# A change to a kernel

A Trainium2 kernel in raw Bass. Each change is traced through the code before it is run; then its result is given, and at the end why.

## The inputs

From the reference program:

~~~python
D_MODEL = 1024
BATCH = 1
SEQ = 256
DEPTH = 2
D_FF = 2816
EPS = 1e-6
Q_BLOCK = 128
NEG_INF = -1e30
MLA_HEADS = 8
MLA_NOPE_DIM = 64
MLA_ROPE_DIM = 32
MLA_V_DIM = 64
MLA_Q_RANK = 256
MLA_KV_RANK = 128
ROPE_BASE = 10000.0
DIFF_HEADS = 8
DIFF_HEAD_DIM = 32
POOL_WINDOWS = (2, 4, 8, 16)
POOL_GROUP = 128
POOL_WIDTH = POOL_GROUP * len(POOL_WINDOWS)
N_BRANCH = 3
BRANCH_WIDTH = 512
DIFF_QK = DIFF_HEADS * 2 * DIFF_HEAD_DIM
DIFF_V = DIFF_HEADS * 2 * DIFF_HEAD_DIM
GATE_WIDTH = N_BRANCH * D_MODEL
IN_SPLITS = (MLA_Q_RANK, MLA_KV_RANK, MLA_ROPE_DIM, DIFF_QK, DIFF_QK, DIFF_V, POOL_WIDTH, GATE_WIDTH)
IN_WIDTH = sum(IN_SPLITS)
SB_HEADS = 8
SB_HEAD_DIM = D_MODEL // SB_HEADS
SB_WIDTH = SB_HEADS * SB_HEAD_DIM
SB_BLOCK = 128
S5_WIDTH = D_MODEL // 2
S5_GROUP = 16
S5_GROUPS = S5_WIDTH // S5_GROUP
S5_STATE = 64
S5_DT_MIN = 1e-3
S5_DT_MAX = 1e-1
EVEN_IN = 4 * SB_WIDTH + 2 * S5_WIDTH
EVEN_MIX = SB_WIDTH + S5_WIDTH
GLA_HEADS = 4
GLA_KEY = D_MODEL // 2
def setup_inputs(seed=0):
    out = dict(first_inputs(seed))
    for name, value in second_inputs(seed + 1).items():
        if name != "x":
            out[name + "_2"] = value
    return out
def setup_inputs(seed=0):
    import zlib
    import numpy as np
    out = dict(_drawn_inputs(seed))
    spreads = {}
    factors = {'ffn1_norm': 3.031,
     'mla_q_norm': 8.0,
     'mla_kv_norm': 8.0,
     'pool_b': 5.53,
     'sb_q_norm_g_2': 8.0,
     'sb_k_norm_g_2': 8.0,
     's5_lambda_re_2': 64.0,
     's5_lambda_im_2': 32.856,
     's5_log_dt_2': 35.016,
     's5_b_re_2': 45.296,
     's5_b_im_2': 46.92,
     's5_c_re_2': 46.624,
     's5_c_im_2': 46.128,
     's5_b_glu_2': 25.773,
     'gla_o_norm_g_2': 17.35}
    for name, (base, spread) in spreads.items():
        noise = np.random.default_rng([zlib.crc32(name.encode()), seed]).standard_normal(out[name].shape)
        drawn = base * np.exp(spread * noise) if base else spread * noise
        out[name] = __import__('jax').numpy.asarray(drawn.astype(out[name].dtype))
    for name, factor in factors.items():
        out[name] = (out[name] * factor).astype(out[name].dtype)
    return out
~~~

## The kernel

This version passes the check below. Parts that the changes do not touch are left out, as marked.

~~~python
from contextlib import ExitStack
from itertools import accumulate
import numpy as np
import concourse.bass as bass
from concourse import mybir
ALU = mybir.AluOpType
ACT = mybir.ActivationFunctionType
AX = mybir.AxisListType
F32 = mybir.dt.float32
F32R = mybir.dt.float32r
I32 = mybir.dt.int32
P = 128
SEQ = 256
D = 1024
DT = D // P
# ... lines 16 to 19 left out
SLOT = 2048
# ... lines 21 to 25 left out
FC = 2 * P
FF_STEPS = D_FF // FC
HEADS = 8
NOPE, ROPE, VD = 64, 32, 64
QK = NOPE + ROPE
MLA_SCALE = QK ** -0.5
DH = 32
DIFF_SCALE = DH ** -0.5
# ... lines 34 to 36 left out
BR = 512
T_TRI, T_CAUSAL, T_STRICT, T_CHUNK = 0, 128, 512, 640
T_SEG, T_CNT, T_INVF, T_SIGN = 768, 1024, 1088, 1089
T_TIME, T_IDENT, T_WIDTH = 1090, 1346, 1474
V_N1, V_NM, V_N2, V_QN, V_KVN, V_SUB = 0, 8, 16, 24, 26, 27
# ... lines 42 to 44 left out
S_CQ, S_CKV, S_DQ, S_UQ, S_UKV, S_DK, S_DV, S_POOL, S_GATE = 0, 1, 2, 4, 5, 6, 8, 10, 12
S_BRANCH, S_OUT, MIX_SLOTS = 24, 30, 34
# ... lines 47 to 66 stand in the diff
TABLE_STEPS = (7, 8, 9)
TABLE_SLOTS = [3 * s + 2 for s in TABLE_STEPS]
LINE, ROOM = 8, 128
def below(rows):
    return (LINE - rows // 4) % ROOM
THREE, SQUARE, FULL, ENTRY = -64, 64, 0, 32
# ... lines 73 to 79 stand in the diff
ODD_AT = [below(FULL if G_V <= n < G_OUT else THREE) for n in range(ODD_SLOTS)]
FIRST_AT, APART_AT, LAST_AT = ffn_at((3, 6)), ffn_at(()), ffn_at(TABLE_SLOTS + [TABLE_SLOTS[1] + 1])
AT = (FIRST_AT + MIX_AT + APART_AT + (APART_AT + MIX_AT + APART_AT) * (DEPTH - 2) + APART_AT + MIX_AT + LAST_AT
# ... lines 83 to 87 left out
    def __init__(self, sem, base=0):
        self.sem, self.base = sem, base
    def __call__(self, count):
        return self.sem, self.base + count
class Core:
    def __init__(self, nc, ctx, weights):
# ... lines 94 to 100 left out
        self.tab = sb("table", [P, T_WIDTH])
        self.constants = sb("constants", [P, 2])
        self.eps, self.quarter = self.constants[:, 0:1], self.constants[:, 1:2]
        self.wh = sb("w_high", [P, RING, SLOT + ROOM], F32R)
        self.wl = sb("w_low", [P, RING, SLOT + ROOM], F32R)
        self.rstd = sb("rstd", [P, SEQ + 2])
        self.h = sb("resid", [P, DT, SEQ])
        self.x = sb("x", [P, 2, DT, SEQ], F32R)
        self.xh, self.xl = self.x[:, 0], self.x[:, 1]
        with ExitStack() as inner:
            self.parts = inner.enter_context(nc.sbuf_tensor("sum_parts", [P, 2, SEQ], F32R))
# ... lines 112 to 115 left out
        self.ones = sb("ones", [P, 5, P])
# ... lines 117 to 119 left out
        self.ps = ctx.enter_context(nc.psum_tensor("ps", [P, 8, 512], F32))
        self.landed = [self.sem(f"landed{j}") for j in range(RING)]
        self.hi_made, self.lo_made, self.done = self.sem("hi_made"), self.sem("lo_made"), self.sem("bank_filled")
        self.resid_done, self.sq_made, self.sum_made, self.mean_made, self.root_made, self.rstd_made = (
            self.sem(s) for s in ("resid_done", "sq_made", "sum_made", "mean_made", "root_made", "rstd_made"))
# ... lines 125 to 128 left out
        self.narrow = {}
# ... lines 130 to 133 left out
    def bank(self, b, width=512):
        return self.ps[:, b, 0:width]
    def halves(self, b):
        return self.ps[:, b, :].rearrange("p (a t) -> p a t", a=2)
# ... lines 138 to 159 left out
    def scale(self, n):
        return self.rstd[:, 0:SEQ].unsqueeze(1).to_broadcast([P, n, SEQ])
    def scale_column(self, t):
        return self.rstd[:, SEQ + t:SEQ + t + 1]
    def made(self, n):
        return PAIR_PARTS if n < 2 else PAIR_PARTS + THIRD_PARTS + n - 2
# ... lines 166 to 179 left out
    def split_low(self, dve, n):
# ... lines 181 to 187 left out
        gained, gain, f = self.narrow[n]
# ... lines 189 to 194 left out
        return self.narrow[n][2] if n in self.narrow and self.narrow[n][2] else SIZES[n]
# ... lines 196 to 198 left out
    def weights_at(self, n, kt, width):
        return (self.slot(w, n)[:, 0:kt * width].rearrange("p (k n) -> p k n", k=kt) for w in (self.wh, self.wl))
def exact3(pe, out, ah, al, bh, bl, start, stop):
    pe.matmul(out, ah, bh, start=start, stop=False, skip_group_check=True)
    pe.matmul(out, ah, bl, start=False, stop=False, skip_group_check=True)
    return pe.matmul(out, al, bh, start=False, stop=stop, skip_group_check=True)
# ... lines 205 to 207 left out
def four_columns(pe, out, w, x):
    for half in range(2):
        for q in range(4):
            k = 4 * half + q
            mm = pe.matmul(out[QUAD * q:QUAD * q + QUAD, :], w[:, k, :], x[:, k, :], start=(half == 0), stop=(half == 1),
                           skip_group_check=True)
    return mm
# ... lines 215 to 217 left out
        for n, bank in enumerate(banks):
# ... lines 219 to 226 left out
def project(c, pe, bank, n, kt, norm=None, tokens=False, width=FC, copies=None, midway={}):
    wh, wl = c.weights_at(n, kt, width)
# ... lines 229 to 237 left out
        xh, xl = (c.xh, c.xl) if copies is None or k >= COPIED else (copies[:, 0], copies[:, 1])
# ... lines 239 to 249 left out
def values_half(c, pe, banks, n, half, between=None):
    wh, wl = c.weights_at(n, DT // 2, 2 * FC)
    pe.wait_ge(c.lo_made, c.made(n))
    for i, bank in enumerate(banks):
# ... lines 254 to 264 left out
B_SUM, COPIED = 3, 1
class Norm:
    def __init__(self, c, i, gain, fed, tokens=None, bank=B_SUM):
        self.c, self.gain, self.fed, self.spare, self.bank = c, gain, fed, c.rt, bank
        self.turned = None if tokens is None else Tally(c.column_made, tokens)
        self.x_high, self.x_low = (Tally(s, 4 * (i - 1) + PIECES) for s in (c.xh_made, c.xl_made))
        self.squared = Tally(c.sq_made, 4 * i)
        self.summed, self.averaged = Tally(c.sum_made, i), Tally(c.mean_made, i)
# ... lines 273 to 311 left out
    def mean(self, pe):
        self.average(pe).then_inc(self.c.mean_made, 1)
# ... lines 314 to 322 left out
    def columns(self, dve):
        c = self.c
        for t in range(2):
            f = slice(t * P, (t + 1) * P)
            ins = dve.tensor_tensor_reduce(self.spare[:, f], c.rstd[:, f], c.tab[:, T_IDENT:T_IDENT + P], 1.0, 0.0, ALU.mult,
                                           ALU.add, c.rstd[:, SEQ + t:SEQ + t + 1])
        ins.then_inc(c.column_made, 1)
# ... lines 330 to 346 left out
    def mean(self, pe):
        pe.wait_ge(self.share_made, 1)
        super().mean(pe)
# ... lines 350 to 363 left out
    def mean(self, pe):
        c, e = self.c, self.e
        pe.wait_ge(e.sum_made, 1)
        pe.matmul(c.bank(B_SUM + 1, SEQ), c.ones[:, 0, :], e.sq[:, 2, :], start=True, stop=True).then_inc(c.mean_made, 1)
# ... lines 368 to 378 left out
    def columns(self, dve):
        c, e = self.c, self.e
        for t in range(2):
            f = slice(t * P, (t + 1) * P)
            ins = dve.tensor_tensor_reduce(e.mix[:, f], e.mix[:, f], c.tab[:, T_IDENT:T_IDENT + P], 1.0, 0.0, ALU.mult,
                                           ALU.add, e.turn[:, t:t + 1])
        c.dve_link(ins)
        dve.scalar_tensor_tensor(out=e.turn[:, 2:4], in0=e.turn[:, 0:2], scalar=EPS, in1=e.turn[:, 0:2], op0=ALU.mult,
                                 op1=ALU.mult)
        dve.reciprocal(c.rstd[:, SEQ:SEQ + 2], e.turn[:, 0:2]).then_inc(c.column_made, 1)
# ... lines 389 to 406 left out
        self.c, self.b, self.base, self.units = c, b, base, units
        self.norm, self.next, self.before, self.aside = norm, following, before, aside
# ... lines 409 to 411 left out
        self.filled = Tally(c.done, units)
    def scalar(self, act):
        c, b, base = self.c, self.b, self.base
# ... lines 415 to 448 left out
        c, b, base = self.c, self.b, self.base
        scale = c.scale(2)
# ... lines 451 to 499 left out
        c, b, base = self.c, self.b, self.base
# ... lines 501 to 546 left out
        c, b, base = self.c, self.b, self.base
# ... lines 548 to 572 left out
        c, b, base = self.c, self.b, self.base
        scale = c.scale(2)
# ... lines 575 to 614 left out
        c, b, base = self.c, self.b, self.base
# ... lines 616 to 678 left out
    for part in PI_PARTS:
        ln(dve.scalar_tensor_tensor(out=ang, in0=turns, scalar=-part, in1=ang, op0=ALU.mult, op1=ALU.add))
    ln(dve.tensor_scalar(ang, ang, PI_LOW, -PI_LOW, ALU.min, ALU.max))
class Setup(Nothing):
    def __init__(self, c, ctx, x, first, table, pos, vectors):
        self.c, self.x, self.first, self.table, self.pos, self.vectors, self.norm = c, x, first, table, pos, vectors, None
# ... lines 685 to 689 left out
        self.rows, self.weights = self.room[:, :, 0, :], self.room[:, :, 1:3, :]
# ... lines 691 to 700 left out
    def pair_high(self, act, b, which=slice(0, 2)):
        c = self.c
        act.activation(self.pair(c.wh, b, which), self.weights[:, b, which, :], ACT.Copy).then_inc(c.hi_made, 1)
    def pair_low(self, dve, b, which=slice(0, 2)):
# ... lines 705 to 725 left out
    def sync(self, sp):
# ... lines 727 to 731 left out
        for b, s in enumerate((self.half_in, c.landed[2])):
            half = slice(b * SLOT // 2, (b + 1) * SLOT // 2)
# ... lines 734 to 820 left out
            act.activation(c.sin[:, :], self.ang[:, :], ACT.Sin).then_inc(self.sines_made, 1)
            act.activation(c.cos[:, :], self.turns[:, :], ACT.Sin).then_inc(self.sines_made, 1)
# ... lines 823 to 830 stand in the diff
         + [(n, 0, "resid") for n in range(S_OUT, MIX_SLOTS)])
def unit_of(n, part=0):
    return next(u for u, x in enumerate(UNITS) if x[:2] == (n, part))
FIRST_KV, FIRST_PAIRED, FIRST_BRANCH = unit_of(S_UKV), unit_of(S_DK), unit_of(S_BRANCH)
def unit_bank(u):
    if FIRST_KV <= u < FIRST_KV + 3:
        return B_S + 1 + u - FIRST_KV
    if u == FIRST_KV + 3:
# ... lines 839 to 855 stand in the diff
    merged_low=4, x_copied=1)
class MixerBuffers:
    def __init__(self, c, ctx):
        sb = lambda n, shape, dt=F32: ctx.enter_context(c.nc.sbuf_tensor(f"mix_{n}", shape, dt))
        self.arena = sb("arena", [P, 10, SEQ])
        self.kr = sb("k_rope", [P, SEQ])
        self.q, self.k, self.v = sb("q", [P, HEADS, SEQ]), sb("k", [P, HEADS, SEQ]), sb("v", [P, 2, HEADS * VD])
        self.dq, self.dk, self.dv = sb("dq", [P, 4, SEQ]), sb("dk", [P, 4, SEQ]), sb("dv", [P, 2, BR])
        self.pp = sb("pool_in", [P, 4, PAD + SEQ])
        self.sc, self.pr = sb("scores", [P, 2, 3 * P]), sb("probs", [P, 2, 3 * P])
        self.bias = sb("bias", [P, 2, 3 * P])
        self.pt = sb("probs_t", [P, 2, 3 * P])
        self.mx, self.nm, self.rs, self.rr = (sb(n, [P, 4]) for n in ("max", "neg_max", "row_sum", "inv_sum"))
# ... lines 869 to 876 left out
class Mixer:
    def __init__(self, c, m, l, base, units, norm, following):
# ... lines 879 to 886 stand in the diff
        return self.m.bias[:, 0, 0:QUAD]
    def half_spread(self):
        return self.m.bias[:, 1, 0:P]
    def diff_root(self):
        return self.m.arena[:, 0, :]
    def gate(self, b, i):
# ... lines 893 to 898 stand in the diff
        c, m, t = self.c, self.m, self.t
        flat = m.arena[:, :, :].rearrange("p a t -> p (a t)")
        pa, pb = (flat[:, i * 4 * (PAD + SEQ):(i + 1) * 4 * (PAD + SEQ)].rearrange("p (g t) -> p g t", g=4)
                  for i in range(2))
        pool.wait_ge(*self.norm.x_low(4))
# ... lines 904 to 910 stand in the diff
            pool.tensor_scalar(m.bias[:, h % 2, :], c.dist[:, :], -SLOPES[h] / DIFF_SCALE, None,
                               ALU.mult).then_inc(t["bias_made"].sem, 1)
        make_bias(0)
        make_bias(1)
        pool.wait_ge(*t["q_roped"](1))
# ... lines 916 to 918 left out
        pool.wait_ge(*t["read_d"](emptied(unit_of(S_POOL + 1))))
# ... lines 920 to 925 left out
        for h in range(2, HEADS):
            make_bias(h)
# ... lines 928 to 934 stand in the diff
            c.split_high(act, base + n + RING)
        def evac(u):
            n, part, _ = UNITS[u]
            bank = unit_bank(u)
            act.wait_ge(*self.filled(u))
# ... lines 940 to 949 left out
            ins.then_inc(t["read_a"].sem, 1)
        def tanh(n):
            act.wait_ge(*t["read_d"](emptied(unit_of(n))))
            act.activation(self.gate_of(n), self.gate_of(n), ACT.Tanh, scale=0.5).then_inc(t["gated"].sem, 1)
        def exps(a):
            maps, scale = (1, MLA_SCALE) if a < HEADS else (2, DIFF_SCALE)
            act.wait_ge(*t["max_made"](a + 1))
            if a:
                act.wait_ge(*t["turned"](a))
            for mm in range(maps):
                for j, cols in enumerate((slice(0, P), slice(P, 3 * P))):
                    i = 2 * mm + j
                    ins = act.activation(m.pr[:, mm, cols], m.sc[:, mm, cols], ACT.Exp, bias=m.nm[:, i:i + 1], scale=scale,
                                         accum_out=m.rs[:, i:i + 1])
            ins.then_inc(t["exped"].sem, 1)
        def copy_turned(a):
            act.wait_ge(*t["turned"](a + 1))
            if a >= 2:
                act.wait_ge(*t["pv_done"](a - 1))
            act.activation(m.pt[:, a % 2, :], c.bank(B_T, 3 * P), ACT.Copy).then_inc(t["turned_copied"].sem, 1)
        def diff_square(p):
            act.wait_ge(*t["o_read"](HEADS // 2 + p + 1))
            act.activation(m.dq[:, p, :], od[:, p, :], ACT.Square).then_inc(t["d_sq"].sem, 1)
        def out_high(p):
            act.wait_ge(*t["pv_done"](2 * p + 2))
# ... lines 975 to 993 stand in the diff
        for p in range(4):
            evac(unit_of(S_UKV, p))
        after(S_UQ)
# ... lines 997 to 999 left out
        act.wait_ge(*self.norm.turned(1))
# ... lines 1001 to 1020 left out
        def merged_high(i):
            act.wait_ge(*t["merged"](i + 5))
            o = m.yh[:, 2 * i:2 * i + 2, :] if i < 2 else m.ph[:, 2 * i - 4:2 * i - 2, :]
            act.activation(o, self.merged(i), ACT.Copy).then_inc(t["merged_high"].sem, 1)
        for n in range(S_BRANCH, S_OUT):
            if n == S_BRANCH:
                act.preload_act_table(ACT.Sqrt)
                act.wait_ge(*t["d_step"](2))
                act.activation(self.diff_root(), c.bank(B_SUMS, SEQ), ACT.Sqrt, bias=c.eps[:, 0:1], scale=1.0 / (2 * DH)).then_inc(t["d_step"].sem, 1)
# ... lines 1030 to 1033 left out
            if n == S_BRANCH + 1:
                act.wait_ge(*t["d_step"](6))
                act.activation(m.yh[:, 4:8, :], m.dk[:, :, :], ACT.Copy).then_inc(t["d_step"].sem, 1)
# ... lines 1037 to 1041 left out
            self.next.square(act, b)
        after(MIX_SLOTS - 1)
# ... lines 1044 to 1050 stand in the diff
                  for i in range(2))
        cqh, cql, kvh, kvl = m.yh[:, 4:6], m.yl[:, 4:6], m.yh[:, 6:7], m.yl[:, 6:7]
        od = m.v[:, :, :].rearrange("p t (a n) -> p (t a) n", n=SEQ)
        def after(n):
            c.split_low(dve, base + n + RING)
        def evac(n):
# ... lines 1057 to 1069 stand in the diff
            elif n >= S_GATE:
                o = self.gate_of(n)
            else:
                i = 2 * (n - S_POOL)
                o = m.pp[:, i:i + 2, PAD:]
            dve.tensor_tensor(o, ps, c.scale(2), ALU.mult).then_inc(t["read_d"].sem, 1)
        def turned(r, rc, x, cos, sin):
            swap = [(i + ROPE // 2) % ROPE for i in range(ROPE)]
            ln(dve.stream_shuffle(r, x, swap))
            ln(dve.tensor_tensor(rc, x, cos, ALU.mult))
            ln(dve.tensor_tensor(r, r, sin, ALU.mult))
# ... lines 1081 to 1098 left out
        def normalise(a):
            diff = a >= HEADS
            pr, rr = m.pr, m.rr
# ... lines 1102 to 1118 left out
        def take_out(a):
# ... lines 1120 to 1122 left out
            if a < HEADS:
                dve.wait_ge(*t["o_high"](p + 1))
                dve.tensor_tensor(m.yl[:, p, :], c.bank(B_O, SEQ), m.yh[:, p, :].bitcast(F32),
                                  ALU.subtract).then_inc(t["o_read"].sem, 1)
            else:
                dve.wait_ge(*t["pv_done"](a + 1))
                dve.tensor_copy(od[:, p - HEADS // 2, :], c.bank(B_O, SEQ)).then_inc(t["o_read"].sem, 1)
        def halves():
            sums, spread, ones = self.half_sums(), self.half_spread(), m.bias[:, 0, QUAD:QUAD + 2]
            for i in range(2):
                rows = slice(P // 2 * i, P // 2 * i + P // 2)
                for x in range(2):
                    dve.memset(sums[rows, QUAD // 2 * x:QUAD // 2 * x + QUAD // 2], float(i == x))
            firsts = c.tab[:, T_IDENT:T_IDENT + P].rearrange("p (g two i) -> p two i g", two=2, i=QUAD // 2)[:, :, 0, :]
            ln(dve.tensor_reduce(ones, firsts, AX.X, ALU.add))
            dve.tensor_copy(spread.rearrange("p (two f) -> p two f", two=2),
                            ones.unsqueeze(2).to_broadcast([P, 2, P // 2])).then_inc(t["d_step"].sem, 1)
        def pool_average(g):
            s = (pa, pb)[g % 2]
            dve.wait_ge(*t["pool_step"](4))
            ln(dve.tensor_tensor(s[:, g, PAD:2 * PAD], s[:, g, PAD:2 * PAD], c.tab[:, T_CNT + PAD * g:T_CNT + PAD * g + PAD],
# ... lines 1144 to 1192 stand in the diff
        after(S_UKV)
        dve.wait_ge(*t["lam_exp"](1))
        ln(dve.tensor_tensor(m.nlam[:, :], m.lam_s[:, 1:2], m.lam_s[:, 0:1], ALU.subtract))
        dve.tensor_tensor(m.nlam[:, :], m.nlam[:, :], V[:, V_INIT:V_INIT + 1], ALU.subtract).then_inc(t["lam_made"].sem, 1)
# ... lines 1197 to 1224 left out
        for n in range(S_BRANCH, S_OUT):
            b, half = BRANCH_ORDER[(n - S_BRANCH) // 2], (n - S_BRANCH) % 2
# ... lines 1227 to 1232 left out
                                         op1=ALU.mult).then_inc(t["read_d"].sem, 1)
# ... lines 1234 to 1255 left out
        for n in range(S_OUT, MIX_SLOTS):
            u, b = unit_of(n), n - S_OUT
            h = c.h[:, 2 * b:2 * b + 2, :]
            dve.wait_ge(*self.filled(u))
# ... lines 1260 to 1265 left out
        after(MIX_SLOTS - 1)
    def tensor(self, pe):
# ... lines 1268 to 1274 stand in the diff
            v = bank_user(u)
            if v is not None:
                kind = UNITS[v][2]
                pe.wait_ge(*(self.resid(emptied(v) - 1) if kind == "resid" else t["read_a" if kind == "act" else "read_d"](emptied(v))))
            return unit_bank(u)
        def plain(n, norm=None, midway={}):
            u = unit_of(n)
            b = bank_free(u)
            if n == FROM_COPIES[0]:
                pe.wait_ge(*t["x_copied"](1))
            project(c, pe, b, base + n, DT, norm=norm, copies=m.copies if n in FROM_COPIES else None,
                    midway=midway).then_inc(c.done, 1)
        def half_slot(n):
            half = n - S_DV
            units = [unit_of(n + 1 - half, i) for i in range(2)]
# ... lines 1290 to 1296 stand in the diff
            for q, o, k in blocks:
                for g in range(4):
                    pair, r = (a + g) // 2, slice(NOPE * (g % 2), NOPE * (g % 2) + NOPE)
# ... lines 1300 to 1323 left out
            mm.then_inc(t["turned"].sem, 1)
# ... lines 1325 to 1354 left out
        def out_part(n, kks):
            u = unit_of(n)
            b = bank_free(u) if kks[0] == 0 else unit_bank(u)
            wh, wl = c.weights_at(base + n, DT, FC)
            pe.wait_ge(c.lo_made, c.made(base + n))
            for kk in kks:
                if n == S_OUT and kk % 2 == 0:
                    pe.wait_ge(*t["merged_low"](kk // 2 + 1))
                xh, xl = (m.yh[:, kk, :], m.yl[:, kk, :]) if kk < 4 else (m.ph[:, kk - 4, :], m.pl[:, kk - 4, :])
                for i in range(2):
                    f = slice(i * P, (i + 1) * P)
# ... lines 1366 to 1398 stand in the diff
        wh, wl = c.weights_at(n, 2, HEADS * QK)
        for p in range(3):
            b = bank_free(unit_of(S_UQ, p))
# ... lines 1402 to 1406 left out
            mm.then_inc(c.done, 1)
        n = base + S_UKV
        pe.wait_ge(c.lo_made, c.made(n))
        wh, wl = (c.slot(w, n) for w in (c.wh, c.wl))
        for p in range(2):
# ... lines 1412 to 1415 left out
            mm.then_inc(c.done, 1)
# ... lines 1417 to 1442 left out
        for n in range(S_BRANCH, S_OUT):
            b = BRANCH_ORDER[(n - S_BRANCH) // 2]
            wh, wl = c.weights_at(base + n, 4, BR)
# ... lines 1446 to 1465 left out
SB_HEADS, SB_DIM = 8, 128
# ... lines 1467 to 1470 left out
UT = S5_W // P
E_FINAL, E_NORM, E_QG, E_KG, E_RE, E_IM, E_DT = 0, 8, 16, 17, 18, 34, 50
E_D, E_BG, O_NORM, O_BG, O_G = 66, 70, 74, 82, 86
# ... lines 1474 to 1481 left out
class Parameters:
    def __init__(self, s5, vec, small, cc, turned, sems):
        self.s5, self.vec, self.cc, self.turned = s5, vec, cc, turned
# ... lines 1485 to 1497 left out
    def angles(self, eng, ln):
        E, T = self.vec, S5_TILES
# ... lines 1500 to 1519 left out
    def coefficient(self, eng, ln):
        E, T = self.vec, S5_TILES
        re, im = E[:, E_RE:E_RE + T], E[:, E_IM:E_IM + T]
        mul = lambda o, u, v: ln(eng.tensor_tensor(o, u, v, ALU.mult))
        add = lambda o, u, v: ln(eng.tensor_tensor(o, u, v, ALU.add))
# ... lines 1525 to 1574 left out
QK_SLOTS, PAIRS = 8, SB_HEADS // 2
# ... lines 1576 to 1578 left out
def even_unit(n, part=0):
# ... lines 1580 to 1594 left out
        self.za, self.rot = sb("za", [P, 8, SEQ]), sb("s5_rot", [P, 4 * SEQ])
        self.decay, self.turn, self.gain = sb("decay", [P, S5_TILES]), sb("turn", [P, S5_TILES]), sb("gain", [P, DT])
# ... lines 1597 to 1600 left out
        self.ident, self.mask = sb("ident", [P, P], F32R), sb("mask", [P, 2, P], F32R)
# ... lines 1602 to 1615 left out
        self.turned = flat(self.za[:, 0:4, :]).rearrange("p (c t n) -> p c t n", c=2, t=S5_TILES)
# ... lines 1617 to 1739 left out
class Even:
    def __init__(self, c, e, base, units, norm, following):
        self.c, self.e, self.base, self.units, self.norm, self.next = c, e, base, units, norm, following
        self.resid = Tally(c.resid_done, 4 * 6)
        sem = lambda n: c.sem(f"even_{n}")
        self.read_a, self.read_d = sem("bank_read_act"), sem("bank_read_dve")
# ... lines 1746 to 1753 left out
    def filled(self, u):
        halves = sum(u >= even_unit(n) for n in (A_V, A_V + 2))
        return self.c.done, self.units + u + halves + 1
    def emptied(self, u):
        kind, count = EVEN_UNITS[u][2], even_emptied(u)
        return {"act": (self.read_a, count), "dve": (self.read_d, count), "resid": self.resid(count)}[kind]
# ... lines 1760 to 1770 left out
        banks = slice(3, 5) if b in (1, 3, 7) else slice(6, 8)
# ... lines 1772 to 1795 left out
    def scalar(self, act):
        c, e, base = self.c, self.e, self.base
        E = e.vec
        def after(n):
            c.split_high(act, base + n + RING)
# ... lines 1801 to 1823 left out
        def columns(j):
            t, gain = (e.q, e.qg) if j < 4 else (e.k, E[:, E_KG:E_KG + 1])
            act.wait_ge(self.q_wide, j + 1)
            act.activation(t[:, 2 * (j % 4):2 * (j % 4) + 2, :], self.wide(j).rearrange("p (h t) -> p h t", h=2), ACT.Copy,
                           scale=gain[:, 0:1]).then_inc(self.q_n, 1)
# ... lines 1829 to 1904 left out
        c, e, base = self.c, self.e, self.base
        E, ln = e.vec, c.dve_link
        def after(n):
            c.split_low(dve, base + n + RING)
        def evac(n):
            u = even_unit(n)
            dve.wait_ge(*self.filled(u))
            if n < A_ZA:
                o = (e.u[:, 2 * n:2 * n + 2, :] if n < A_ZB else self.z(n)).rearrange("p a (two k) -> p a two k", two=2)
                dve.tensor_tensor(o, c.halves(even_bank(u)).rearrange("p a (k two) -> p a two k", two=2),
                                  c.scale(2).rearrange("p a (k two) -> p a two k", two=2), ALU.mult).then_inc(self.read_d, 1)
            else:
                dve.tensor_tensor(self.z(n), c.halves(even_bank(u)), c.scale(2), ALU.mult).then_inc(self.read_d, 1)
# ... lines 1918 to 2032 left out
    def tensor(self, pe):
        c, e, base = self.c, self.e, self.base
        E = e.vec
        def bank_free(u):
            if u == A_IN_AMID:
                pe.wait_ge(*self.norm.fed(3))
            elif u >= 3:
                pe.wait_ge(*self.emptied(u - 3))
            return even_bank(u)
# ... lines 2042 to 2207 left out
        self.c, self.o, self.E, self.base, self.norm, self.out = c, o, E, base, norm, out
        c.narrow[base + G_R] = c.dist[:, 0:DT * QUAD].rearrange("p (k n) -> p k n", k=DT), norm.gain, 0
        self.before = Tally(c.resid_done, 4 * 6)
        sem = lambda n: c.sem(f"odd_{n}")
        self.read_a, self.read_d, self.added = sem("bank_read_act"), sem("bank_read_dve"), sem("out_added")
# ... lines 2213 to 2219 left out
    def filled(self, n):
        return self.c.done, FILLED[self.base + n]
    def filled_half(self, n):
        return self.c.done, FILLED[self.base + n - (n - G_V) % 2 + 1] - 1 + (n - G_V) % 2
    def emptied(self, n):
        return {"act": self.read_a, "dve": self.read_d, "add": self.added}[odd_by(n)], odd_emptied(n)
# ... lines 2226 to 2243 left out
        c, o, base, E = self.c, self.o, self.base, self.E
        H, every = GLA_HEADS, self.every
        def after(n):
            c.split_high(act, base + n + RING)
        def evac(n):
            i, t = (n - G_V) % 2, o.v if n < G_Z else o.z
            f = slice(2 * FC * ((n - G_V) // 2 % 2), 2 * FC * ((n - G_V) // 2 % 2) + 2 * FC)
            act.wait_ge(*self.filled_half(n))
            act.activation(t[:, i, f], c.bank(odd_bank(n)), ACT.Copy if n < G_Z else ACT.Silu,
                           scale=c.scale_column(i)).then_inc(self.read_a, 1)
# ... lines 2254 to 2322 left out
        c, o, base, E = self.c, self.o, self.base, self.E
        H, every, chunks, ln = GLA_HEADS, self.every, self.chunks, c.dve_link
        q, k, x, a, g, e1, kd, kx, sc = o.q, o.k, o.x, o.a, o.g, o.e1, o.kd, o.kx, o.sc
        def after(n):
            c.split_low(dve, base + n + RING)
        def evac(n):
            dve.wait_ge(*self.filled(n))
            bank = odd_bank(n)
            if n == G_R:
                dve.tensor_tensor(o.r[:, :], c.bank(bank, SEQ), c.rstd[:, 0:SEQ], ALU.mult).then_inc(self.read_d, 1)
                return
            t, i = (q, G_Q.index(n)) if n in G_Q else (k, n - G_K)
            dve.tensor_tensor(t[:, 2 * i:2 * i + 2, :], c.halves(bank), c.scale(2), ALU.mult).then_inc(self.read_d, 1)
# ... lines 2336 to 2434 left out
        c, o, base, E = self.c, self.o, self.base, self.E
        H = GLA_HEADS
        q, k, v, sc, sz, kd, kx = o.q, o.k, o.v, o.sc, o.sz, o.kd, o.kx
        ident = c.tab[:, T_IDENT:T_IDENT + P]
        def bank_free(n):
            if n >= 3:
                pe.wait_ge(*self.emptied(n - 3))
            else:
                pe.wait_ge(*self.before(6 + n))
            return odd_bank(n)
# ... lines 2445 to 2562 left out
def model_kernel(nc, x, first, pos, table, weights, vectors, second, out):
    with ExitStack() as ctx:
# ... lines 2565 to 2569 left out
        gain = lambda at: c.vec[:, at:at + DT]
# ... lines 2571 to 2584 left out
        setup.norm, norms[0].rows, norms[0].share_made = norms[0], setup.rows, setup.share_made
# ... lines 2586 to 2639 left out
def tiles(w, cols):
    k, n = w.shape
    return w.reshape(k // P, P, n // cols, cols).transpose(2, 1, 0, 3).reshape(n // cols, P, -1)
def half_tiles(w, cols):
    t = tiles(w, cols)
    return t.reshape(len(t), P, 2, -1).transpose(0, 2, 1, 3).reshape(2 * len(t), P, -1)
def slots(parts):
    parts = [a for p in parts for a in p]
    out = np.zeros((len(parts), P, SLOT), np.float32)
    for n, a in enumerate(parts):
        out[n, :, :a.shape[-1]] = a
    return out
# ... lines 2652 to 2656 left out
def ffn_slots(gate, up, down):
    down = down.reshape(FF_STEPS, 2, P, D).transpose(0, 2, 1, 3).reshape(FF_STEPS, P, -1)
    out = np.zeros((FF_SLOTS, P, SLOT), np.float32)
    for at, parts in ((gate_at, tiles(gate, FC)), (up_at, tiles(up, FC)), (down_at, down)):
        for s, part in enumerate(parts):
            out[at(s)] = part
    return out
# ... lines 2664 to 2674 stand in the diff
def rows(v):
    return v.reshape(-1, P).T
# ... lines 2677 to 2691 left out
def shape_table():
# ... lines 2693 to 2702 left out
    half = ROPE // 2
# ... lines 2704 to 2711 left out
    return slots([tiles(x, FC) for x in (u, zb, za, q, k)] + [half_tiles(v, 2 * FC), tiles(w_glu, S5_W), tiles(w_out, P)])
# ... lines 2713 to 2726 left out
    for part, (bs, cs) in enumerate((("s5_b_re_2", "s5_c_re_2"), ("s5_b_im_2", "s5_c_im_2"))):
# ... lines 2728 to 2774 left out
~~~

## The check

Each version is built for the chip and then run in the instruction-level simulator with its race detector on. The run must end, and the outputs must be finite and agree with the reference within bounds. A version can fail by a data race, a semaphore race, a deadlock, NaN or inf, wrong values, a read of memory that it has not written, or a refusal by the build. The simulator fills memory that was never written with NaN and refuses most reads of bytes that still belong to an earlier tile.

## Change 1, to the kernel above

~~~diff
--- before.py
+++ after.py
@@ -47,20 +47,20 @@
 A_U, A_ZB, A_ZA, A_Q, A_K, A_V, A_GLU, A_OUT, EVEN_SLOTS = 0, 2, 4, 8, 12, 16, 20, 21, 29
 G_R, G_Q, G_K, G_V, G_Z, G_OUT, ODD_SLOTS = 2, (0, 1), 3, 5, 9, 13, 17
 QUAD = 32
-KV_RANK = 128
+Q_RANK, KV_RANK = 256, 128
 EVEN_K = 12
 EVEN_OUT = EVEN_K * P
 FF_FILLS = [1] * (FF_SLOTS - 1) + [4]
 FF_TILES, SLOT_TILES = 2 * FF_STEPS, SLOT // FC
 FF_ENDS = [(FF_TILES * (p + 1) - 1) // SLOT_TILES for p in range(4)]
 APART_FILLS = [1] * (2 * FF_STEPS) + [2 if m in FF_ENDS and m < LAST else 1 for m in range(FF_STEPS)]
-MIX_FILLS = [{S_UQ: 3, S_UKV: 4}.get(n, 2 if n == S_DV + 1 or S_BRANCH <= n < S_OUT else 1) for n in range(MIX_SLOTS)]
+MIX_FILLS = [{S_CKV: 2, S_UQ: 3, S_UKV: 4}.get(n, 2 if n == S_DV + 1 or S_BRANCH <= n < S_OUT else 1) for n in range(MIX_SLOTS)]
 EVEN_FILLS = [2 if n in (A_V + 1, A_V + 3, A_GLU) else 1 for n in range(EVEN_SLOTS)]
 ODD_FILLS = [2 if n in (G_V + 1, G_V + 3, G_Z + 1, G_Z + 3, ODD_SLOTS - 1) else 1 for n in range(ODD_SLOTS)]
 FF_UNITS, MIX_UNITS = sum(FF_FILLS), sum(MIX_FILLS)
 FILLED = list(accumulate((APART_FILLS + MIX_FILLS + APART_FILLS) * (DEPTH - 1) + APART_FILLS + MIX_FILLS + FF_FILLS
                          + EVEN_FILLS + ODD_FILLS))
-MIX_SIZE = {S_CKV: DT * (KV_RANK + QUAD), S_UQ: 2 * HEADS * QK, S_UKV: HEADS * (NOPE + VD)}
+MIX_SIZE = {S_UQ: 2 * HEADS * QK, S_UKV: HEADS * (NOPE + VD)}
 SIZES = (([SLOT] * FF_SLOTS + [MIX_SIZE.get(n, SLOT) for n in range(MIX_SLOTS)] + [SLOT] * FF_SLOTS) * DEPTH
          + [EVEN_OUT if n >= A_OUT else SLOT for n in range(EVEN_SLOTS)]
          + [DT * QUAD if n == G_R else SLOT for n in range(ODD_SLOTS)])
@@ -73,7 +73,7 @@
 MIX_ENTRIES, EVEN_ENTRIES = (S_UQ, S_BRANCH + 2), (A_GLU,)
 def ffn_at(entries):
     return [below(ENTRY if n in entries else THREE) for n in range(FF_SLOTS)]
-MIX_AT = [below(FULL if S_DV <= n < S_POOL else ENTRY if n in MIX_ENTRIES else THREE)
+MIX_AT = [below(FULL if n < S_DQ or S_DV <= n < S_POOL else ENTRY if n in MIX_ENTRIES else THREE)
           for n in range(MIX_SLOTS)]
 EVEN_AT = [below(SQUARE if A_Q <= n < A_V else FULL if A_V <= n < A_GLU else ENTRY if n in EVEN_ENTRIES else THREE)
            for n in range(EVEN_SLOTS)]
@@ -823,8 +823,9 @@
 FROM_COPIES = [n for n in range(S_GATE, S_BRANCH - 1) if n != S_GATE + 2]
 BRANCH_ORDER = (0, 2, 1)
 GATE_ORDER = (2, 0, 1)
-B_S, B_POOL, B_T, B_O, B_SUMS, B_SPREAD = 2, 4, 6, 7, 3, 4
-UNITS = ([(n, 0, "dve") for n in range(S_UQ)] + [(S_UQ, p, "act") for p in range(3)]
+B_S, B_POOL, B_T, B_O, B_SUMS, B_SPREAD, B_DQ = 2, 4, 6, 7, 3, 4, 4
+LATENTS = Q_RANK + KV_RANK + ROPE
+UNITS = ([(S_CQ, 0, None), (S_CKV, 0, "act"), (S_CKV, 1, "dve")] + [(n, 0, "dve") for n in range(S_DQ, S_UQ)] + [(S_UQ, p, "act") for p in range(3)]
          + [(S_UKV, p, "act") for p in range(4)] + [(n, 0, "dve") for n in range(S_DK, S_DV)]
          + [(S_DV, 0, None), (S_DV + 1, 0, "act"), (S_DV + 1, 1, "act")] + [(n, 0, "dve") for n in range(S_POOL, S_BRANCH)]
          + [(n, p, "dve") for n in range(S_BRANCH, S_OUT) for p in range(2)]
@@ -839,17 +840,19 @@
         return 1
     if UNITS[u][2] is None:
         return None
+    if UNITS[u][0] == S_DQ + 1:
+        return B_DQ
     whole = sum(x[2] is not None for x in UNITS[FIRST_PAIRED:u])
     if FIRST_PAIRED <= u < FIRST_BRANCH:
         return whole % 2
-    return (u + 2) % 3 if u >= FIRST_BRANCH else u % 3
+    return (u + 1) % 3 if u >= FIRST_BRANCH else (u - 1) % 3
 def bank_user(u):
     return next((v for v in range(u - 1, -1, -1) if unit_bank(v) == unit_bank(u)), None)
 def emptied(u):
     return sum(x[2] == UNITS[u][2] for x in UNITS[:u + 1])
 MIX_SEMS = dict(
-    read_a=emptied(unit_of(S_DV + 1, 1)), read_d=emptied(unit_of(S_OUT - 1, 1)), latent_sq=3, latent_sum=1, latent_rt=1,
-    latent_n=3, latent_hi=2, latent_lo=2, latent_diag=1, latent_wide=1, fold_made=2, krope_step=4, q_roped=1,
+    read_a=emptied(unit_of(S_DV + 1, 1)), read_d=emptied(unit_of(S_OUT - 1, 1)), latent_sq=2, latent_sum=1, latent_rt=1,
+    latent_scale=1, latent_turned=1, latent_hi=2, latent_lo=2, krope_step=2, q_roped=1,
     scored=16, scores_read=16, max_made=16, exped=16, probs_made=16, turned=16, turned_copied=16, pv_done=16, o_high=4,
     o_read=8, bias_made=8, lam_sum=1, lam_exp=1, lam_made=2, pool_zero=3, pool_step=4, pool_avg=4, pool_w=1, pool_y=4,
     pool_h=1, pool_l=1, gated=S_BRANCH - S_GATE, d_sq=4, d_step=8, merged=8, merged_high=4,
@@ -879,8 +882,8 @@
         self.c, self.m, self.base, self.units, self.norm, self.next = c, m, base, units, norm, following
         self.resid = following.fed
         self.t = {n: Tally(m.sems[n], l * MIX_SEMS[n]) for n in MIX_SEMS}
-        self.fold = m.pt[:, 1, 0:P]
-        c.narrow[base + S_CKV] = m.pt[:, 0, 0:DT * QUAD].rearrange("p (k n) -> p k n", k=DT), norm.gain, DT * KV_RANK
+        self.rows = m.arena[:, 2:6, :].rearrange("p (x a) t -> p x (a t)", x=2)
+        self.squares = (m.arena[:, 0, :], m.arena[:, 1, 0:KV_RANK]), (m.arena[:, 6, :], m.arena[:, 7, 0:KV_RANK])
     def filled(self, u):
         return self.c.done, self.units + u + 1
     def half_sums(self):
@@ -893,6 +896,12 @@
         return (self.m.q, self.m.k, self.c.sq)[b][:, 2 * i:2 * i + 2, :]
     def merged(self, i):
         return self.m.q[:, 2 * i:2 * i + 2, :]
+    def latent_bank(self, x):
+        return self.c.bank(unit_bank(unit_of(S_CKV, x)))
+    def key_columns(self, x):
+        return self.latent_bank(x)[:, LATENTS - ROPE:LATENTS].unsqueeze(1).to_broadcast([P, P // ROPE, ROPE])
+    def key_rows(self, x):
+        return self.rows[:, x, Q_RANK + KV_RANK:].rearrange("p (g i) -> p g i", i=ROPE)
     def gate_of(self, n):
         return self.gate(GATE_ORDER[(n - S_GATE) // 4], (n - S_GATE) % 4)
     def gpsimd(self, pool):
@@ -904,7 +913,7 @@
         for part, x in enumerate((c.xh, c.xl)):
             ins = pool.tensor_scalar(m.copies[:, part], x[:, 0:COPIED, :].bitcast(F32), 1.0, None, ALU.mult)
         ins.then_inc(t["x_copied"].sem, 1)
-        pool.wait_ge(*t["krope_step"](4))
+        pool.wait_ge(*t["krope_step"](2))
         def make_bias(h):
             if h >= 2:
                 pool.wait_ge(*t["scores_read"](HEADS + h - 1))
@@ -928,7 +937,6 @@
     def scalar(self, act):
         c, m, t, base = self.c, self.m, self.t, self.base
         V = c.vec
-        cq, ckv, nrm = m.arena[:, 0:2], m.arena[:, 2:3], m.arena[:, 3:6]
         cqh, kvh = m.yh[:, 4:6], m.yh[:, 6:7]
         od = m.v[:, :, :].rearrange("p t (a n) -> p (t a) n", n=SEQ)
         def after(n):
@@ -975,19 +983,28 @@
             act.activation(m.yh[:, p, :], c.bank(B_O, SEQ), ACT.Copy).then_inc(t["o_high"].sem, 1)
         after(S_CQ)
         self.norm.root(act)
+        for x in range(2):
+            act.wait_ge(*self.filled(unit_of(S_CKV, x)))
+            for j, (cols, n) in enumerate(((slice(0, Q_RANK), Q_RANK), (slice(Q_RANK, LATENTS - ROPE), KV_RANK))):
+                ins = act.activation(self.squares[x][j], self.latent_bank(x)[:, cols], ACT.Square, scale=float(n ** -0.5),
+                                     accum_out=m.rs[:, 2 * x + j:2 * x + j + 1])
+            ins.then_inc(t["latent_sq"].sem, 1)
         after(S_CKV)
-        act.wait_ge(*t["read_d"](2))
-        act.activation(nrm[:, 0:2, :], cq[:, :, :], ACT.Square).then_inc(t["latent_sq"].sem, 1)
-        act.activation(nrm[:, 2, :], ckv[:, 0, :], ACT.Square).then_inc(t["latent_sq"].sem, 1)
         act.wait_ge(*t["latent_sum"](1))
-        act.activation(m.rs[:, :], c.bank(B_T, 4), ACT.Sqrt, bias=c.eps[:, 0:1]).then_inc(t["latent_rt"].sem, 1)
+        act.activation(m.rs[:, :], m.rs[:, :], ACT.Sqrt, bias=c.eps[:, 0:1]).then_inc(t["latent_rt"].sem, 1)
+        act.wait_ge(*t["latent_scale"](1))
+        act.activation(self.rows[:, 0, 0:Q_RANK], self.latent_bank(0)[:, 0:Q_RANK], ACT.Copy, scale=m.rr[:, 0:1])
+        act.activation(self.rows[:, 0, Q_RANK:LATENTS - ROPE], self.latent_bank(0)[:, Q_RANK:LATENTS - ROPE], ACT.Copy,
+                       scale=m.rr[:, 1:2])
+        act.activation(self.key_rows(0), self.key_columns(0), ACT.Copy, scale=c.scale_column(0)).then_inc(t["read_a"].sem, 1)
         act.preload_act_table(ACT.Exp)
         after(S_DQ)
-        act.wait_ge(*t["latent_n"](3))
-        act.activation(cqh[:, :, :], nrm[:, 0:2, :], ACT.Copy).then_inc(t["latent_hi"].sem, 1)
-        act.activation(kvh[:, 0, :], nrm[:, 2, :], ACT.Copy).then_inc(t["latent_hi"].sem, 1)
-        act.wait_ge(*t["krope_step"](3))
-        act.activation(m.kr[:, :], c.bank(B_O, SEQ), ACT.Copy).then_inc(t["krope_step"].sem, 1)
+        act.wait_ge(*t["latent_turned"](1))
+        for i in range(2):
+            ins = act.activation(cqh[:, i, :], c.halves(B_T)[:, i, :], ACT.Copy, scale=V[:, V_QN + i:V_QN + i + 1])
+        ins.then_inc(t["latent_hi"].sem, 1)
+        act.activation(kvh[:, 0, :], c.halves(B_O)[:, 0, :], ACT.Copy, scale=V[:, V_KVN:V_KVN + 1]).then_inc(t["latent_hi"].sem, 1)
+        act.activation(m.kr[:, :], c.halves(B_O)[:, 1, :], ACT.Copy).then_inc(t["krope_step"].sem, 1)
         after(S_DQ + 1)
         for p in range(3):
             evac(unit_of(S_UQ, p))
@@ -1044,7 +1061,6 @@
     def vector(self, dve):
         c, m, t, base = self.c, self.m, self.t, self.base
         V, ln = c.vec, c.dve_link
-        cq, ckv, nrm = m.arena[:, 0:2], m.arena[:, 2:3], m.arena[:, 3:6]
         rot, rcos = m.arena[:, 6:8], m.arena[:, 8:10]
         flat = m.arena[:, :, :].rearrange("p a t -> p (a t)")
         pa, pb = (flat[:, i * 4 * (PAD + SEQ):(i + 1) * 4 * (PAD + SEQ)].rearrange("p (g t) -> p g t", g=4)
@@ -1057,13 +1073,7 @@
             u = unit_of(n)
             ps = c.halves(unit_bank(u))
             dve.wait_ge(*self.filled(u))
-            if n == S_CKV:
-                dve.tensor_tensor(m.kr[:, :], ps[:, 1, :], c.rstd[:, 0:SEQ], ALU.mult).then_inc(t["krope_step"].sem, 1)
-                dve.tensor_tensor(ckv[:, 0, :], ps[:, 0, :], c.rstd[:, 0:SEQ], ALU.mult).then_inc(t["read_d"].sem, 1)
-                return
-            if n == S_CQ:
-                o = cq[:, :, :]
-            elif n < S_UQ:
+            if n < S_UQ:
                 o = m.dq[:, 2 * (n - S_DQ):2 * (n - S_DQ) + 2, :]
             elif n < S_DV:
                 o = m.dk[:, 2 * (n - S_DK):2 * (n - S_DK) + 2, :]
@@ -1144,49 +1154,48 @@
                                  ALU.mult))
             dve.scalar_tensor_tensor(out=m.pp[:, g, PAD:], in0=s[:, g, PAD:], scalar=1.0 / POOL_W[g], in1=m.pp[:, g, PAD:],
                                      op0=ALU.mult, op1=ALU.subtract).then_inc(t["pool_avg"].sem, 1)
-        summed = m.pt[:, 0, DT * QUAD:DT * QUAD + QUAD]
-        dve.tensor_reduce(summed, c.tab[:, T_IDENT:T_IDENT + P].rearrange("p (g i) -> p i g", i=QUAD), AX.X,
-                          ALU.add).then_inc(t["fold_made"].sem, 1)
-        dve.wait_ge(*t["fold_made"](1))
-        dve.tensor_copy(self.fold.rearrange("p (g i) -> p g i", i=QUAD),
-                        summed.unsqueeze(1).to_broadcast([P, 4, QUAD])).then_inc(t["fold_made"].sem, 1)
         ln(dve.tensor_tensor(m.lam_p[:, :, :], V[:, V_LAM:V_LAM + 64].rearrange("p (a d) -> p a d", a=2),
                              V[:, V_LAM + 64:V_LAM + 128].rearrange("p (a d) -> p a d", a=2), ALU.mult))
         dve.tensor_reduce(m.lam_s[:, :], m.lam_p[:, :, :], AX.X, ALU.add).then_inc(t["lam_sum"].sem, 1)
         dve.tensor_tensor(m.subl[:, :], V[:, V_SUB:V_SUB + 1], V[:, V_INIT + 1:V_INIT + 2], ALU.mult).then_inc(t["lam_made"].sem, 1)
         self.norm.reciprocal(dve)
-        evac(S_CQ)
-        evac(S_CKV)
-        after(S_CQ)
+        self.norm.columns(dve)
         dve.wait_ge(*t["latent_sq"](2))
-        dve.tensor_tensor(nrm[:, 0, :], nrm[:, 0, :], nrm[:, 1, :], ALU.add).then_inc(t["latent_sq"].sem, 1)
-        after(S_CKV)
+        for x in range(2):
+            ins = dve.tensor_scalar(m.rs[:, 2 * x:2 * x + 2], m.rs[:, 2 * x:2 * x + 2], c.scale_column(x), c.scale_column(x),
+                                    ALU.mult, ALU.mult)
+        ins.then_inc(t["latent_sum"].sem, 1)
         dve.wait_ge(*t["latent_rt"](1))
         ln(dve.reciprocal(m.rr[:, :], m.rs[:, :]))
-        dve.tensor_tensor(rot[:, :, :].rearrange("p a t -> p (a t)").rearrange("p (a t) -> p a t", a=4),
-                          c.tab[:, T_IDENT:T_IDENT + P].unsqueeze(1).to_broadcast([P, 4, P]),
-                          m.rr[:, :].unsqueeze(2).to_broadcast([P, 4, P]), ALU.mult).then_inc(t["latent_diag"].sem, 1)
+        for x in range(2):
+            ins = dve.tensor_scalar(m.rr[:, 2 * x:2 * x + 2], m.rr[:, 2 * x:2 * x + 2], c.scale_column(x), None, ALU.mult)
+        ins.then_inc(t["latent_scale"].sem, 1)
+        dve.wait_ge(*t["latent_scale"](1))
+        dve.wait_ge(*self.filled(unit_of(S_CKV, 1)))
+        dve.tensor_scalar(self.rows[:, 1, 0:Q_RANK], self.latent_bank(1)[:, 0:Q_RANK], m.rr[:, 2:3], None, ALU.mult)
+        dve.tensor_scalar(self.rows[:, 1, Q_RANK:LATENTS - ROPE], self.latent_bank(1)[:, Q_RANK:LATENTS - ROPE],
+                          m.rr[:, 3:4], None, ALU.mult)
+        dve.tensor_scalar(self.key_rows(1), self.key_columns(1), c.scale_column(1), None, ALU.mult).then_inc(t["read_d"].sem, 1)
+        after(S_CQ)
+        after(S_CKV)
+        evac(S_DQ)
+        dve.wait_ge(*t["latent_hi"](2))
+        for i in range(2):
+            ins = dve.scalar_tensor_tensor(out=cql[:, i, :], in0=c.halves(B_T)[:, i, :], scalar=V[:, V_QN + i:V_QN + i + 1],
+                                           in1=cqh[:, i, :].bitcast(F32), op0=ALU.mult, op1=ALU.subtract)
+        ins.then_inc(t["latent_lo"].sem, 1)
+        dve.scalar_tensor_tensor(out=kvl[:, 0, :], in0=c.halves(B_O)[:, 0, :], scalar=V[:, V_KVN:V_KVN + 1],
+                                 in1=kvh[:, 0, :].bitcast(F32), op0=ALU.mult, op1=ALU.subtract).then_inc(t["latent_lo"].sem, 1)
+        after(S_DQ)
         dve.wait_ge(*t["krope_step"](1))
         turned(rcos[:, 1, :], rcos[:, 0, :], m.kr[:, :], c.cos[:, :], c.sin[:, :])
         dve.tensor_tensor(m.kr[:, :], rcos[:, 0, :], rcos[:, 1, :], ALU.add).then_inc(t["krope_step"].sem, 1)
-        dve.wait_ge(*t["latent_wide"](1))
-        for i in range(2):
-            dve.scalar_tensor_tensor(out=nrm[:, i, :], in0=cq[:, i, :], scalar=V[:, V_QN + i:V_QN + i + 1],
-                                     in1=c.halves(B_T)[:, 0, :], op0=ALU.mult, op1=ALU.mult).then_inc(t["latent_n"].sem, 1)
-        dve.scalar_tensor_tensor(out=nrm[:, 2, :], in0=ckv[:, 0, :], scalar=V[:, V_KVN:V_KVN + 1],
-                                 in1=c.halves(B_T)[:, 1, :], op0=ALU.mult, op1=ALU.mult).then_inc(t["latent_n"].sem, 1)
-        evac(S_DQ)
-        dve.wait_ge(*t["latent_hi"](2))
-        dve.tensor_tensor(cql[:, :, :], nrm[:, 0:2, :], cqh[:, :, :].bitcast(F32), ALU.subtract).then_inc(t["latent_lo"].sem, 1)
-        dve.tensor_tensor(kvl[:, 0, :], nrm[:, 2, :], kvh[:, 0, :].bitcast(F32), ALU.subtract).then_inc(t["latent_lo"].sem, 1)
-        self.norm.columns(dve)
-        after(S_DQ)
         evac(S_DQ + 1)
         after(S_DQ + 1)
         q_rope = m.arena[:, 0:2]
         both = lambda x: x[:, :].unsqueeze(1).to_broadcast([P, 2, SEQ])
         dve.wait_ge(*t["read_a"](emptied(unit_of(S_UQ, 0))))
-        dve.wait_ge(*t["krope_step"](4))
+        dve.wait_ge(*t["krope_step"](2))
         turned(rot[:, :, :], rcos[:, :, :], q_rope, both(c.cos), both(c.sin))
         dve.tensor_tensor(m.q[:, HEADS // 2:HEADS // 2 + 2, :], rcos[:, :, :], rot[:, :, :], ALU.add).then_inc(t["q_roped"].sem, 1)
         after(S_UQ)
@@ -1268,7 +1277,6 @@
         c, m, t, base = self.c, self.m, self.t, self.base
         V = c.vec
         ident = c.tab[:, T_IDENT:T_IDENT + P]
-        nrm, rot = m.arena[:, 3:6], m.arena[:, 6:8]
         cqh, cql, kvh, kvl = m.yh[:, 4:6], m.yl[:, 4:6], m.yh[:, 6:7], m.yl[:, 6:7]
         od = m.v[:, :, :].rearrange("p t (a n) -> p (t a) n", n=SEQ)
         def bank_free(u):
@@ -1290,7 +1298,7 @@
             values_half(c, pe, (unit_bank(u) if half else bank_free(u) for u in units), base + n, half)
         def four_scores(a):
             pe.wait_ge(*t["q_roped"](1))
-            pe.wait_ge(*t["krope_step"](4))
+            pe.wait_ge(*t["krope_step"](2))
             if a:
                 pe.wait_ge(*t["scores_read"](a))
             blocks = ((slice(0, P), slice(0, P), slice(0, P)), (slice(P, SEQ), slice(P, 3 * P), slice(0, SEQ)))
@@ -1366,33 +1374,36 @@
                     mm = exact3(pe, c.halves(b)[:, i, :], wh[:, kk, f], wl[:, kk, f], xh, xl,
                                 kk == 0 and i == 0, kk == DT - 1)
             return mm
-        plain(S_CQ, norm=self.norm)
-        n, u = base + S_CKV, unit_of(S_CKV)
-        b = bank_free(u)
-        wh, wl = c.weights_at(n, DT, KV_RANK)
-        pe.wait_ge(c.lo_made, c.made(n))
-        for kk in range(DT):
-            exact3(pe, c.halves(b)[:, 0, :], wh[:, kk, :], wl[:, kk, :], c.xh[:, kk, :], c.xl[:, kk, :], kk == 0, kk == DT - 1)
-        self.norm.mean(pe)
-        four_columns(pe, c.halves(b)[:, 1, :], c.narrow[n][0], c.h).then_inc(c.done, 1)
-        def latent_sums():
-            pe.wait_ge(*t["latent_sq"](3))
-            for i, part in enumerate((0, 2)):
+        def latents(n):
+            half = n - S_CQ
+            banks = [unit_bank(u) if half else bank_free(u) for u in (unit_of(S_CKV, 0), unit_of(S_CKV, 1))]
+            wh, wl = c.weights_at(base + n, DT // 2, 2 * FC)
+            pe.wait_ge(c.lo_made, c.made(base + n))
+            for k in range(DT // 2):
+                kk = half * DT // 2 + k
+                if kk % 2 == 0:
+                    pe.wait_ge(*self.norm.x_low(kk // 2 + 1))
+                if kk == DT - 1:
+                    self.norm.mean(pe)
                 for x in range(2):
-                    mm = pe.matmul(c.bank(B_T)[:, 2 * i + x:2 * i + x + 1], nrm[:, part, x * P:(x + 1) * P],
-                                   c.ones[:, 1 + i, 0:1], start=True, stop=True)
-            mm.then_inc(t["latent_sum"].sem, 1)
-        def latent_factors():
-            pe.wait_ge(*t["latent_diag"](1))
-            pe.matmul(c.bank(B_T), c.ones[:, 3, :], rot[:, :, :].rearrange("p a t -> p (a t)"), start=True,
-                      stop=True).then_inc(t["latent_wide"].sem, 1)
-        def key_sum():
-            pe.wait_ge(*t["fold_made"](2))
-            pe.wait_ge(*t["krope_step"](2))
-            pe.matmul(c.bank(B_O, SEQ), self.fold, m.kr[:, :], start=True, stop=True).then_inc(t["krope_step"].sem, 1)
+                    s = slice(x * P, (x + 1) * P)
+                    mm = exact3(pe, c.bank(banks[x], LATENTS), c.xh[:, kk, s], c.xl[:, kk, s], wh[:, k, 0:LATENTS],
+                                wl[:, k, 0:LATENTS], kk == 0, kk == DT - 1)
+                    if kk == DT - 1:
+                        mm.then_inc(c.done, 1)
+            if not half:
+                mm.then_inc(c.done, 1)
+        def latent_turn():
+            pe.wait_ge(*t["read_a"](emptied(unit_of(S_CKV, 0))))
+            pe.wait_ge(*t["read_d"](emptied(unit_of(S_CKV, 1))))
+            for x in range(2):
+                for j in range(4):
+                    mm = pe.transpose(c.halves(B_T + j // 2)[:, j % 2, x * P:(x + 1) * P], self.rows[:, x, j * P:(j + 1) * P], ident)
+            mm.then_inc(t["latent_turned"].sem, 1)
+        latents(S_CQ)
+        latents(S_CKV)
         plain(S_DQ)
-        latent_sums()
-        plain(S_DQ + 1, midway={3: latent_factors, 6: key_sum})
+        plain(S_DQ + 1, midway={3: latent_turn})
         n = base + S_UQ
         pe.wait_ge(c.lo_made, c.made(n))
         pe.wait_ge(*t["latent_lo"](2))
@@ -2664,11 +2675,12 @@
 def mixer_slots(w_in, w_uq, w_ukv, w_branch, w_out):
     cut = np.cumsum((0, 256, KV_RANK + ROPE, 512, 512, 512, 512))
     cq, ckv, dq, dk, dv, pool = (w_in[:, a:b] for a, b in zip(cut, cut[1:]))
-    ckv = np.concatenate([tiles(ckv[:, 0:KV_RANK], KV_RANK), tiles(ckv[:, KV_RANK:], ROPE)], 2)
+    latents = np.zeros((D, 2 * FC), np.float32)
+    latents[:, 0:cut[2]] = np.concatenate([cq, ckv], 1)
     by_part = lambda w, a: np.concatenate([x.reshape(len(w), -1) for x in np.split(w.reshape(len(w), HEADS, -1), [a], 2)], 1)
     uq = np.roll(by_part(w_uq, NOPE), HEADS * ROPE, 1)
     gate = [w_in[:, cut[-1] + D * b:cut[-1] + D * (b + 1)] for b in GATE_ORDER]
-    return slots([tiles(cq, FC), ckv, tiles(dq, FC), tiles(uq, HEADS * QK),
+    return slots([half_tiles(latents, 2 * FC), tiles(dq, FC), tiles(uq, HEADS * QK),
                   tiles(by_part(w_ukv, NOPE), HEADS * P),
                   tiles(dk, FC), half_tiles(dv, BR), tiles(pool, FC)] + [tiles(g, FC) for g in gate]
                  + [tiles(w_branch[b], BR) for b in BRANCH_ORDER] + [tiles(w_out, FC)])
~~~

### Trace

1. The hunks in order.
 - Constants: `Q_RANK`; `MIX_FILLS[S_CKV]` becomes 2; the special `MIX_SIZE` of S_CKV goes, so its slot is a full 2048.
 - `MIX_AT`: slots 0 and 1 become FULL.
 - UNITS: S_CQ becomes a bankless unit, S_CKV gets an act and a dve unit; `B_DQ = 4`; bank formulas shift by one.
 - `MIX_SEMS`: latent counts change, krope_step goes 4 to 2.
 - Mixer: `narrow` and `fold` go; `rows`, `squares`, `latent_bank`, `key_columns`, `key_rows` appear.
 - gpsimd: its krope wait is now 2.
 - scalar: squares from PSUM with `accum_out` into `m.rs`, in-place Sqrt, scaled rows, copies from B_T and B_O.
 - vector: `norm.columns` moves up, then scaling of `m.rs`, `m.rr`, rows for x=1, low parts.
 - tensor: `latents` twice, `latent_turn`; the sum, diagonal and fold matmuls go.
 - Host: one 512-wide `latents` matrix in two half slots.

2. Units and banks. Now u0 is (CQ, None), u1 and u2 are CKV 0 and 1, u3 is DQ, u4 is DQ+1, u5-7 are UQ, u8-11 are UKV. `(u - 1) % 3` gives u1 bank 0, u2 bank 1, u3 bank 2, UQ banks 1, 2, 0; u4 has bank 4. UQ p0 waits read_d for u2, p1 for u3, p2 read_a for u1. For branch units, `(u + 1) % 3` offsets the one added unit. Bank 4's next printed user is u9, whose bank_user is u4; the UKV lines with its call are left out. The banks agree.

3. Done counts. `latents(S_CQ)` increments once after k=3 (`if not half`); `latents(S_CKV)` increments at kk=7 for x=0 and for x=1. That is 1 + 2, as MIX_FILLS has it. `filled(u)` is units + u + 1, so u1 needs 2 and u2 needs 3. This closes.

4. Weights. `weights_at(n, 4, 512)` takes 2048 columns, the whole slot. `half_tiles(latents, 2*FC)` makes two slots of four k-tiles. Columns 0:256 are cq, 256:384 ckv, 384:416 the rope key; 416:512 are zeros that the matmul does not read. The output is 416 fp32 in one bank, start at kk=0 and stop at kk=7. `first_mm` clears only its own bank, and each bank has one group. Closed.

5. Semaphore totals. latent_sq 2 (ACT, once per x); latent_sum 1, latent_rt 1, latent_scale 1, latent_turned 1; latent_hi 2 and latent_lo 2; krope_step is ACT's copy, then DVE's add, 2. read_a gains one through `key_rows(0)`, matching the act unit. All agree with MIX_SEMS, so the next layer's bases hold.

6. Can the chain stop? PE fills u1 and u2 after `norm.mean`. ACT takes root, squares, then waits latent_sum; DVE takes reciprocal, columns, waits latent_sq(2), increments latent_sum. ACT gives latent_rt, DVE gives latent_scale, ACT and DVE write rows, and PE transposes midway in DQ+1. No wait points back along this chain in the printed lines.

7. Values. Square with scale n^-0.5 and accumulation gives mean x². Multiplied by rstd twice, plus eps, rooted, inverted and multiplied by rstd, it is the factor for raw x. Key columns repeat four times in 384:512; the transpose puts them in `halves(B_O)[:, 1]`. The arithmetic is right.

8. Arena. Squares for x=0 use arena 0 and 1, for x=1 use 6 and 7, and rows use 2 to 5. PE reads rows before latent_turned; `turned` into rcos and rot comes later. `q_rope` in arena 0:2 is written by ACT after its own squares. No overlap is left open in the printed lines.

9. The DVE sequence around the moved call:
 `self.norm.reciprocal(dve)`
 `self.norm.columns(dve)`
 `dve.wait_ge(*t["latent_sq"](2))`
 `dve.tensor_scalar(m.rs[:, 2 * x:2 * x + 2], ..., c.scale_column(x), c.scale_column(x), ...)`.
 `columns` is printed whole: for t=0 and t=1 it writes the accumulator output `c.rstd[:, SEQ + t]`, and the last increments `column_made`. `scale_column(x)` is those same bytes, [P,1]. Does DVE wait on `column_made` before the read? It does not. Could latent_sq(2) stand for it? ACT increments that after its squares, which depend on `filled(u1)` and `filled(u2)` and on its own root, none of which follows the column writes. Nothing on that path orders the write before the read.

10. Does program order on DVE suffice? The Trainium skill on VectorE says the drain does not make a same-engine read-after-write safe: a [P,1] statistic used as the next op's scalar operand was read stale. It also says one intervening DVE op removed that on the chip. Here t=1 stands between column 0's write and its read, and the x=0 scaling between column 1's pair, so staleness is not certain on silicon. A race detector asks for an ordering, however. The kernel itself treats this as needing one: the other `columns` calls `c.dve_link(ins)` between its `tensor_tensor_reduce` and the reader of `e.turn`, and the new code waits on its own `latent_scale(1)`. The pair in step 9 has neither, so it is an unordered write and read of rstd[:, 256:258].

11. Later readers of the columns. The scaling of `m.rr` comes after latent_rt, which follows latent_sum, which DVE increments after the columns. ACT's `key_rows(0)` follows latent_scale. Those are ordered; only the first reader is exposed. For the reciprocal ahead of columns, its lines are left out, so its link is not judged.

12. PSUM bank 7. ACT increments latent_hi to 2 on the kvh copy, then reads `c.halves(B_O)[:, 1, :]` into kr. DVE, released by latent_hi(2), does two ops on bank 6 and then reads `c.halves(B_O)[:, 0, :]` for kvl. DVE waits krope_step(1) only afterwards. The two reads of bank 7 on the same quadrants have no order. The Trainium skill on PSUM counts a ScalarE read with a VectorE read as a collision. On a chip timing may keep them apart, since DVE does two ops first, so a collision there is possible rather than certain.

13. Operand legality. Transposes take fp32 rows and fp32 identity into PSUM; the DVE ops take one PSUM tensor input each; pool does not touch PSUM. Nothing printed is refused.

14. Weighing. Counts, banks, arena and values close. The first fault met is step 9's, a DVE read of `scale_column(x)` with no wait on `column_made`; it is unordered on every schedule. Step 12 is a second fault of the same class. The forecast is a data race, with doubt only over how strictly same-engine accesses are judged.

Verdict before the run: it fails with a data race (chance of passing: 24 in 100).

### Result

The version failed with a data race.

~~~text
RaceCondition: Single-core race (core 0)
READ(rstd) without proper synchronization with prior op WRITE(rstd) which is DVE instruction #146, but this READ is only synchronized with DVE instructions through #145.
Prior Instruction I-2833 : DVE TENSOR_TENSOR_REDUCE wait:S[rstd_made]>=2 out=[dt.float32@rms_set:[[256, 128], [1, 128]], dt.float32@rstd_set+256:[[258, 128], [1, 1]]] in=[dt.float32@rstd_set:[[258, 128], [1, 128]], dt.float32@table_set+1346:[[1474, 128], [1, 128]], 0, 1] isa_opcode=174 verify=True op_name=TENSOR_TENSOR_REDUCE rd1_en=True subdim=0 shape=CustomDveShape.TTSS imm2=0.0 row=1 perf_max=0 stateful=False 
Current Instruction I-2836 : DVE TensorScalarPtr wait:S[mix_latent_sq]>=2 out=[dt.float32@mix_row_sum_set:[[4, 128], [1, 2]]] in=[dt.float32@mix_row_sum_set:[[4, 128], [1, 2]], dt.float32@rstd_set+256:[[258, 128], [1, 1]], dt.float32@rstd_set+256:[[258, 128], [1, 1]]] op0=AluOpType.mult reverse0=False op1=AluOpType.mult reverse1=False apply_transpose=False is_tensor_scalar_addr=False is_scalar_tensor_tensor=False is_tensor_tensor_scan=False negate_second_output=False 
~~~

## Trying a fix

Step 9 found it: I-2833, DVE #146, writes `rstd_set+256`; I-2836 reads it, synchronized only through #145. The consumer must wait for `self.norm.turned(1)`, which also covers column 1. Step 12's bank 7 overlap is mended by taking `krope_step(1)` before `kvl`.

~~~diff
--- before.py
+++ after.py
@@ -1161,4 +1161,5 @@
         self.norm.reciprocal(dve)
         self.norm.columns(dve)
+        dve.wait_ge(*self.norm.turned(1))
         dve.wait_ge(*t["latent_sq"](2))
         for x in range(2):
@@ -1185,8 +1186,8 @@
                                            in1=cqh[:, i, :].bitcast(F32), op0=ALU.mult, op1=ALU.subtract)
         ins.then_inc(t["latent_lo"].sem, 1)
+        dve.wait_ge(*t["krope_step"](1))
         dve.scalar_tensor_tensor(out=kvl[:, 0, :], in0=c.halves(B_O)[:, 0, :], scalar=V[:, V_KVN:V_KVN + 1],
                                  in1=kvh[:, 0, :].bitcast(F32), op0=ALU.mult, op1=ALU.subtract).then_inc(t["latent_lo"].sem, 1)
         after(S_DQ)
-        dve.wait_ge(*t["krope_step"](1))
         turned(rcos[:, 1, :], rcos[:, 0, :], m.kr[:, :], c.cos[:, :], c.sin[:, :])
         dve.tensor_tensor(m.kr[:, :], rcos[:, 0, :], rcos[:, 1, :], ALU.add).then_inc(t["krope_step"].sem, 1)
~~~

The last column write increments `column_made`, and DVE now waits for that count before either scalar read. ACT's key copy precedes `krope_step(1)` without needing `kvl`, so the earlier wait adds no cycle and still covers the rotation's read of `m.kr`. No increment changes, so the totals stay. The main risk is a second race in the new latent path or its buffer reuse, hidden by this early stop; the printed order shows none. Chance of passing: 80 in 100.

The patched version passed the check.

The run confirms that the patched program passes, race check included; it was not run on a chip. The `turned(1)` wait cures the race by ordering both column writes before their first reader. Moving `krope_step(1)` orders the two reads of bank 7 and gives up their possible overlap: the `kvl` op now waits for ACT's `kr` copy. No run tested that move alone, so its need is not proven.

## Why change 1 failed

Rule, from the Trainium skill on VectorE: the drain does not make a same-engine read-after-write safe. Before the change `columns` stood after the latent work, and ACT has a printed wait on `self.norm.turned(1)`, with the mixer's reads of the columns after it in left-out lines; no printed DVE op of the mixer took the columns as its scalar.

On a chip the harm is unclear: the skill page measured stale scalars with no intervening op and says one intervening DVE op removes it. Here t = 1 lies between for column 256 and the x = 0 scaling for column 257.

The trace in hindsight. Steps 9 and 10 decided it, and both hold. Step 2 left the UKV call for bank 4 to unprinted lines, and step 11 left the reciprocal's link unjudged. The result settles step 10's doubt: this checker does demand an ordering inside DVE. The failing run stopped before step 12's bank 7 reads, so no run shows whether the checker would report them.

To carry over. When a change puts a write ahead of a read of the same bytes on the same engine, per-partition scalars included, look for an explicit drain between them or a wait that covers the write's completion: on the producer's own semaphore, or on the increment of a later compute instruction of that engine. A wait on another engine's semaphore orders the pair only if that engine had waited, directly or through other engines, for the producer or for a later compute instruction of the producer's engine.
